# A change to a kernel

A Trainium2 kernel in raw Bass. Each change is traced through the code before it is run; then its result is given, and at the end why.

## The inputs

From the reference program:

~~~python
D_MODEL = 1024
BATCH = 1
SEQ = 128
DEPTH = 2
DEC_BATCH = 1
DEC_SEQ = 256
PAST_LEN = 128
GRID_W = 64
N_HEADS_NA = 8
HEAD_DIM_NA = 64
WIN_H = 8
WIN_W = 16
N_HEADS_MLA = 8
QK_NOPE_DIM = 64
QK_ROPE_DIM = 32
V_HEAD_DIM = 64
Q_LORA_RANK = 256
KV_LORA_RANK = 128
D_NA = N_HEADS_NA * HEAD_DIM_NA
D_MLA = N_HEADS_MLA * V_HEAD_DIM
D_MIX = D_NA + D_MLA
PROJ_SPLITS = (D_NA, 2 * D_NA, 3 * D_NA, 3 * D_NA + Q_LORA_RANK, 3 * D_NA + Q_LORA_RANK + KV_LORA_RANK)
D_IN_PROJ = 3 * D_NA + Q_LORA_RANK + KV_LORA_RANK + QK_ROPE_DIM
N_EXPERTS = 16
N_EXPERT_GROUPS = 4
EXPERTS_PER_GROUP = N_EXPERTS // N_EXPERT_GROUPS
GROUP_SCORE_K = 2
TOP_K = 2
D_EXPERT = 512
ROPE_THETA = 10000.0
RMS_EPS = 1e-6
Q_BLOCK = 128
NA_SCALE = HEAD_DIM_NA ** -0.5
MLA_SCALE = (QK_NOPE_DIM + QK_ROPE_DIM) ** -0.5
kernel_name = 'natten_mla_grouped_moe_prefix_dit'
~~~

The reference program's inputs, by name, type and shape:

~~~text
x_prompt: float32 [1, 128, 1024]
x_sample: float32 [1, 256, 1024]
cache_nat_k: float32 [1, 2, 128, 8, 64]
cache_nat_v: float32 [1, 2, 128, 8, 64]
cache_mla_ckv: float32 [1, 2, 128, 128]
cache_mla_krope: float32 [1, 2, 128, 32]
c: float32 [1, 1024]
c_ctx: float32 [1024]
norm1_g: float32 [2, 1024]
norm2_g: float32 [2, 1024]
w_ada: float32 [2, 1024, 6144]
b_ada: float32 [2, 6144]
w_in: float32 [2, 1024, 1952]
q_norm_g: float32 [2, 256]
w_uq: float32 [2, 256, 768]
kv_norm_g: float32 [2, 128]
w_ukv: float32 [2, 128, 1024]
rpb: float32 [2, 8, 15, 31]
w_out: float32 [2, 1024, 1024]
w_router: float32 [1024, 16]
b_router: float32 [16]
w_gate: float32 [2, 16, 1024, 512]
w_up: float32 [2, 16, 1024, 512]
w_down: float32 [2, 16, 512, 1024]
final_norm_g: float32 [1024]
~~~

## The kernel

This version passes the check below. Parts that the changes do not touch are left out, as marked.

~~~python
import numpy as np
import concourse.bass as bass
from concourse import mybir
from contextlib import ExitStack
P = 128
D = 1024
KD = D // P
CTX, LAT = 128, 256
TOK = CTX + LAT
NT = TOK // P
DEPTH = 2
HEADS, HD = 8, 64
ROPE = 32
QKD = HD + ROPE
RANK_Q, RANK_KV = 256, 128
D_NA = HEADS * HD
REST = RANK_Q + RANK_KV + ROPE
PAST = 128
GRID = 64
WIN_H, WIN_W = 8, 16
RPB_ROWS, RPB_COLS = 2 * WIN_H - 1, 2 * WIN_W - 1
E_ALL, GROUPS, E_GROUP = 16, 4, 4
F = 512
SLOT = 4096
NSLOT = 4
EPS = 1e-6
NA_SCALE = HD ** -0.5
MLA_SCALE = QKD ** -0.5
SEGS = ((0, CTX, 0), (CTX, TOK, 1))
ADA_EARLY = 4
W_REST, W_V, W_Q, W_K, W_UQ, W_UKV = 4, 5, 6, 7, 8, 9
ADA_LATE = 10
W_OUT = 18
W_MOE = 20
MAIN_SLOTS = W_MOE + GROUPS * 3 * E_GROUP
PASSES = GROUPS + 2
LAYER_SLOTS = W_MOE + PASSES * 3 * E_GROUP
assert W_MOE % NSLOT == 0 and (3 * E_GROUP) % NSLOT == 0
IT_REST, IT_V, IT_QK, IT_KOUT, IT_KC, IT_CQT, IT_CKVT, IT_KRT = 0, 3, 6, 14, 15, 16, 18, 19
IT_QM, IT_VM, IT_KM, IT_QMT, IT_OT, IT_HTOK, ITEMS = 20, 26, 30, 38, 46, 54, 60
UNITS = 24
STEPS = 512
MSTEPS = 32
SKEW = 512
SKEW_HEAD = P * (SKEW + 1)
OUT_DMAS = 4
C_ID, C_TRI, C_ONE, C_IOTA, C_MASK, C_COS, C_SIN, C_GIDX, C_N = 0, 128, 256, 384, 512, 576, 640, 704, 712
class Steps:
    def __init__(self, eng, sem, base):
        self.eng, self.sem, self.base, self.n = eng, sem, base, 0
    def did(self, ins):
        ins.then_inc(self.sem, 1)
        self.n += 1
    def sync(self):
        self.eng.wait_ge(self.sem, self.base + self.n)
    def close(self, share):
        assert self.n <= share, self.n
        if self.n < share:
            self.eng.sem_inc(self.sem, share - self.n)
def build(nc, a, outs, scratch, skewed):
    f32, i32 = mybir.dt.float32, mybir.dt.int32
    ALU, ACT, AX = mybir.AluOpType, mybir.ActivationFunctionType, mybir.AxisListType
    with ExitStack() as ctx:
        arena = ctx.enter_context(nc.sbuf_tensor("arena", [P, 53000], f32))
        top = [0]
        def take(n):
            at = top[0]
            top[0] += n
            assert top[0] <= 53000, top[0]
            return arena[:, at:at + n]
        def tiles(ap, n):
            return ap.rearrange("p (a b) -> p a b", a=n)
        ring = take(NSLOT * SLOT)
        xT = tiles(take(KD * TOK), KD)
        hT_flat = take(KD * TOK)
# ... lines 76 to 96 left out
        kr = tiles(take(4 * QKD), 4)
# ... lines 98 to 112 left out
        hidT = [tiles(latent_flat[:, 7940 + 512 * i:8452 + 512 * i], 4) for i in range(2)]
        consts = take(C_N)
        ident = consts[:, C_ID:C_ID + P]
        tri = consts[:, C_TRI:C_TRI + P]
        ones = consts[:, C_ONE:C_ONE + P]
        iota = consts[:, C_IOTA:C_IOTA + P]
        mask = consts[:, C_MASK:C_MASK + GRID]
        cos = tiles(consts[:, C_COS:C_COS + 64], 2)
        sin = tiles(consts[:, C_SIN:C_SIN + 64], 2)
        gidx = tiles(consts[:, C_GIDX:C_GIDX + 8], 2)
        w_r = tiles(take(KD * E_ALL), KD)
        b_r = take(E_ALL)
        rows = k_out[:, 0:3 * P]
        vec = tiles(take(3 * 66), 3)
        cond = take(16).rearrange("p (k s) -> p k s", k=8)
        cond_e = take(16)
        kvg = tiles(take(2 * P), 2)
        rstd = take(TOK)
        mod = take(96).rearrange("p (c k s) -> p c k s", c=6, k=KD)
        gain = take(32).rearrange("p (n k s) -> p n k s", n=2, k=KD)
        eps = take(1)
        stat = take(6)
        rstat = take(6)
        neg_max = take(8)
        sums = take(8)
        rsum = take(4)
        rope_t = take(256)
        pad = bias_flat[:, 0:RPB_ROWS * GRID]
        rt = tiles(take(12 * 48), 12)
        cmp = take(4 * 48)
        one_hot, rk1, slot_of = tiles(take(12), NT), tiles(take(12), NT), tiles(take(18), NT)
        gates4 = tiles(take(12), NT)
        small = tiles(take(8 * 8), 8)
        prod = tiles(take(12), NT)
        ctl_f = take(4)
        ctl = ctx.enter_context(nc.sbuf_tensor("ctl", [P, 4], i32))
        psum = ctx.enter_context(nc.psum_tensor("psum", [P, 8, 512], f32))
        bank = [psum[:, b, :] for b in range(8)]
        def sem(name):
            return ctx.enter_context(nc.semaphore(name))
        consts_in, rows_in, x_in, router_in, pad_in = (sem(n) for n in ("consts_in", "rows_in", "x_in", "router_in", "pad_in"))
        cache_in = sem("cache_in")
        pad_zero, skew_stored, pad_ready, rpb_stored, bias_in, bias_ready, kr_zero = (sem(n) for n in (
            "pad_zero", "skew_stored", "pad_ready", "rpb_stored", "bias_in", "bias_ready", "kr_zero"))
        x_ps, x_evac = sem("x_ps"), sem("x_evac")
        vec_ps, vec_ready, cond_ready, eps_ready = sem("vec_ps"), sem("vec_ready"), sem("cond_ready"), sem("eps_ready")
        cond_exp = sem("cond_exp")
        slot_full = [sem(f"slot_full{i}") for i in range(NSLOT)]
        slot_free = sem("slot_free")
        mod_ready = sem("mod_ready")
        sq_ready, ss_ps, std_ready, xn_ready, h_ready = (sem(n) for n in ("sq_ready", "ss_ps", "std_ready", "xn_ready", "h_ready"))
        item_ps, item_act, item_dve = sem("item_ps"), sem("item_act"), sem("item_dve")
        lora_stat, lora_norm, kr_ready, q_roped, kr_spread = (sem(n) for n in ("lora_stat", "lora_norm", "kr_ready", "q_roped", "kr_spread"))
        score_ps, max_ready, exp_ready, probT_ps, probT_act, probT_dve, o_ps, o_ready = (sem(n) for n in (
            "score_ps", "max_ready", "exp_ready", "probT_ps", "probT_act", "probT_dve", "o_ps", "o_ready"))
        wo_ps, x_updated = sem("wo_ps"), sem("x_updated")
        logit_ps, logit_exp, hot_ready, rank_ps, routed = (sem(n) for n in ("logit_ps", "logit_exp", "hot_ready", "rank_ps", "routed"))
        sel_ready, gather_ps, hg_act, hg_dve, selT_ps, selT_ready = (sem(n) for n in (
            "sel_ready", "gather_ps", "hg_act", "hg_dve", "selT_ps", "selT_ready"))
        tanh_ready, hid_ready, hidT_ps, hidT_ready, y_act, y_dve, scat_ps, scat_done = (sem(n) for n in (
# ... lines 173 to 175 left out
        out_free, stored_y = sem("out_free"), sem("stored_y")
        stored, y_ready, y_ps = sem("stored"), sem("y_ready"), sem("y_ps")
        block = ctx.enter_context(nc.Block())
        def item_free(eng, l, j):
            prev = j - 4
            s = item_act if j % 2 == 0 else item_dve
            if prev >= 0:
                eng.wait_ge(s, ITEMS // 2 * l + prev // 2 + 1)
        def item_wait(eng, l, j):
            eng.wait_ge(item_act if j % 2 == 0 else item_dve, ITEMS // 2 * l + j // 2 + 1)
        def passed(eng):
            eng.sem_inc(past, 1)
        def used(l, n):
            return LAYER_SLOTS * l + (NSLOT + n)
        def pass_used(l, p):
            return LAYER_SLOTS * l + 12 * p + (NSLOT + W_MOE)
        def slot(n):
            s = n % NSLOT
            return ring[:, s * SLOT:(s + 1) * SLOT]
        def overflow(eng, l, o, owned, body):
            used = eng.value_load(ctl[0:1, o:o + 1], min_val=0, max_val=1)
            with eng.If(used > 0):
                body()
            with eng.Else():
                for s, before, share in owned:
                    eng.wait_ge(s, before)
                    eng.sem_inc(s, share)
        @block.sync
        def _(sp):
            sp.dma_start(consts, a["consts"]).then_inc(consts_in, 16)
            sp.dma_start(tokx[:, 0, :], a["x_prompt"][0, :, :]).then_inc(x_in, 16)
            sp.dma_start(tokx[:, 1:3, :], a["x_sample"].rearrange("b (t p) d -> p (b t) d", p=P)).then_inc(x_in, 16)
            for i in range(NSLOT):
                sp.sem_inc(slot_free, 1)
            def load(l, n, dst, src, count=None):
                sp.wait_ge(slot_free, LAYER_SLOTS * l + (n if count is None else count) + 1)
                passed(sp)
                sp.dma_start(dst, src).then_inc(slot_full[n % NSLOT], 16)
            def cols(w, l, lo, hi):
                return w[bass.ds(l, 1), :, lo:hi].rearrange("a (k p) n -> p (a k) n", p=P)
            def expert_loads(l, group, first):
                seq = [("g", 0), ("u", 0), ("g", 1), ("u", 1), ("d", 0), ("g", 2), ("u", 2), ("d", 1),
                       ("g", 3), ("u", 3), ("d", 2), ("d", 3)]
                for i, (kind, e) in enumerate(seq):
                    w = {"g": a["w_gate"], "u": a["w_up"], "d": a["w_down"]}[kind]
                    src = w[bass.ds(l, 1), bass.ds(group * E_GROUP + e, 1), :, :].rearrange("a b (k p) n -> p (a b k) n", p=P)
                    load(l, i, slot(i).rearrange("p (k n) -> p k n", k=4 if kind == "d" else 8), src, first + i)
            with sp.Fori(0, DEPTH) as l:
                for n in range(ADA_EARLY):
                    load(l, n, tiles(slot(n), KD), cols(a["w_ada"], l, 512 * n, 512 * n + 512))
                load(l, W_REST, tiles(slot(W_REST)[:, 0:KD * REST], KD), cols(a["w_in"], l, 3 * D_NA, 3 * D_NA + REST))
                load(l, W_V, tiles(slot(W_V), KD), cols(a["w_in"], l, 2 * D_NA, 3 * D_NA))
                load(l, W_Q, tiles(slot(W_Q), KD), cols(a["w_in"], l, 0, D_NA))
                load(l, W_K, tiles(slot(W_K), KD), cols(a["w_in"], l, D_NA, 2 * D_NA))
                load(l, W_UQ, tiles(slot(W_UQ)[:, 0:2 * HEADS * QKD], 2), cols(a["w_uq"], l, 0, HEADS * QKD))
                load(l, W_UKV, tiles(slot(W_UKV)[:, 0:D], 1), cols(a["w_ukv"], l, 0, D))
                for i in range(8):
                    c = 512 * (ADA_EARLY + i)
                    load(l, ADA_LATE + i, tiles(slot(ADA_LATE + i), KD), cols(a["w_ada"], l, c, c + 512))
                for i in range(2):
                    load(l, W_OUT + i, tiles(slot(W_OUT + i), KD), cols(a["w_out"], l, 512 * i, 512 * i + 512))
                with sp.Fori(0, GROUPS) as p:
                    expert_loads(l, p, 12 * p + W_MOE)
                sp.wait_ge(routed, l + 1)
                passed(sp)
                for o in range(2):
                    p = GROUPS + o
                    group = sp.value_load(ctl[0:1, 2 + o:3 + o], min_val=0, max_val=GROUPS - 1)
                    owned = [(slot_full[s], 16 * (LAYER_SLOTS // NSLOT * l + (W_MOE + 12 * p) // NSLOT), 48) for s in range(NSLOT)]
                    overflow(sp, l, o, owned, lambda: expert_loads(l, group, W_MOE + 12 * p))
            for t in range(NT):
                sp.wait_ge(y_ready, t + 1)
                dst = outs[0][0, :, :] if t == 0 else outs[1][0, P * (t - 1):P * t, :]
                sp.dma_start(dst, tokx[:, t, :]).then_inc(stored_y, 16)
            sp.wait_ge(out_free, DEPTH + 1)
            sp.wait_ge(stored_y, 16 * NT)
        @block.gpsimd
        def _(pool):
            st = Steps(pool, pool_step, 0)
            pool.memset(pad[0:16, :], 0.0).then_inc(pad_zero, 1)
            pool.memset(kr[:, :, :], 0.0).then_inc(kr_zero, 1)
            pool.memset(rows[:, :], 0.0).then_inc(kr_zero, 1)
            pool.wait_ge(pad_zero, 1)
            padv = pad[0:16, :].rearrange("p (r c) -> p r c", r=RPB_ROWS)
            pool.dma_start(padv[:, :, 0:RPB_COLS], a["rpb"].rearrange("l h r c -> (l h) r c")).then_inc(pad_in, 16)
            pool.wait_ge(kr_zero, 2)
            for l in range(DEPTH):
                at = rows[:, P * l:P * l + P]
                pool.dma_start(at[0:48, :], a["b_ada"][l, :].rearrange("(r c) -> r c", c=P)).then_inc(rows_in, 16)
                pool.dma_start(at[48:56, :], a["norm1_g"][l, :].rearrange("(r c) -> r c", c=P)).then_inc(rows_in, 16)
                pool.dma_start(at[56:64, :], a["norm2_g"][l, :].rearrange("(r c) -> r c", c=P)).then_inc(rows_in, 16)
                pool.dma_start(at[64:66, :], a["q_norm_g"][l, :].rearrange("(r c) -> r c", c=P)).then_inc(rows_in, 16)
            at = rows[:, 2 * P:3 * P]
            pool.dma_start(at[0:8, :], a["c_ctx"].rearrange("(r c) -> r c", c=P)).then_inc(rows_in, 16)
            pool.dma_start(at[8:16, :], a["c"][0, :].rearrange("(r c) -> r c", c=P)).then_inc(rows_in, 16)
            pool.dma_start(at[16:24, :], a["final_norm_g"].rearrange("(r c) -> r c", c=P)).then_inc(rows_in, 16)
            pool.dma_start(w_r, a["w_router"].rearrange("(k p) e -> p k e", p=P)).then_inc(router_in, 16)
            pool.dma_start(b_r, a["b_router"].partition_broadcast(P)).then_inc(router_in, 16)
            for l in range(DEPTH):
                pool.dma_start(kvg[:, l, :], a["kv_norm_g"][l, :].partition_broadcast(P)).then_inc(router_in, 16)
            pool.wait_ge(pad_in, 16)
            pool.tensor_scalar(pad[0:16, :], pad[0:16, :], 1.0 / NA_SCALE, None, ALU.mult).then_inc(pad_ready, 1)
            pool.wait_ge(pad_ready, 1)
            pool.dma_start(scratch.ap(), pad[0:16, :]).then_inc(rpb_stored, 16)
            pool.wait_ge(rpb_stored, 16)
            pitch = RPB_ROWS * GRID
            for l in range(DEPTH):
                src = bass.AP(scratch, l * HEADS * pitch + 5 * GRID + WIN_W - P, [[0, P], [pitch, HEADS], [1, SKEW]])
                dst = bass.AP(skewed, l * HEADS * SKEW_HEAD, [[SKEW + 1, P], [SKEW_HEAD, HEADS], [1, SKEW]])
                pool.dma_start(dst, src).then_inc(skew_stored, 16)
            pool.wait_ge(skew_stored, 32)
            pool.wait_ge(consts_in, 16)
            pool.sem_inc(out_free, 1)
            pool.sem_inc(o_ready, 1)
            def skew_rows(l):
                v = skewed.ap()[bass.ds(l, 1), :, 0:P * SKEW].rearrange("l h (p n) -> p (l h) n", p=P)
                return v[:, :, P - 1:P - 1 + 6 * GRID]
            with pool.Fori(0, DEPTH) as l:
                st = Steps(pool, pool_step, 8 * l)
# ... lines 295 to 297 left out
                pool.dma_start(ckvn[:, 1, :], a["cache_mla_ckv"][0, bass.ds(l, 1), :, :].rearrange("l p d -> p (l d)")).then_inc(cache_in, 16)
                pool.dma_start(kr[:, 1, HD:QKD], a["cache_mla_krope"][0, bass.ds(l, 1), :, :].rearrange("l p d -> p (l d)")).then_inc(cache_in, 16)
                pool.dma_start(bias, skew_rows(l)).then_inc(bias_in, 16)
                pool.wait_ge(bias_in, 16 * l + 16)
                b4 = bias.rearrange("p h (j c) -> p (h j) c", c=GRID)
                pool.tensor_tensor(b4, b4, mask.unsqueeze(1).to_broadcast([P, HEADS * 6, GRID]), ALU.add).then_inc(bias_ready, 1)
                pool.wait_ge(bias_ready, l + 1)
                item_wait(pool, l, IT_KRT)
# ... lines 306 to 311 left out
                pool.dma_start(outs[4][0, bass.ds(l, 1), :, :].rearrange("l p d -> p (l d)"), ckvn[:, 0, :]).then_inc(stored, 16)
                pool.dma_start(outs[5][0, bass.ds(l, 1), :, :].rearrange("l p d -> p (l d)"), kr[:, 0, HD:QKD]).then_inc(stored, 16)
                pool.wait_ge(stored, 16 * OUT_DMAS * l + 16 * OUT_DMAS)
                pool.sem_inc(out_free, 1)
        def copy_out(eng, l, parity, lo, hi, dst, width=512, parts=P, scale=None, after=None):
            for j in range(lo, hi):
                if j % 2 != parity:
                    continue
                i = j - lo
                eng.wait_ge(item_ps, ITEMS * l + j + 1)
                w = width(i) if callable(width) else width
                out = dst(i)
                src = bank[j % 4][0:parts, 0:w]
                if len(out.shape) == 3:
                    src = src.rearrange("p (a b) -> p a b", a=out.shape[1])
                if parity == 0:
                    if scale is None:
                        ins = nc.scalar.activation(out, src, ACT.Copy)
                    else:
                        ins = nc.scalar.activation(out, src, ACT.Copy, scale=scale(i))
                    ins.then_inc(item_act, 1)
                else:
                    if scale is None:
                        ins = nc.vector.tensor_copy(out, src)
                    else:
                        ins = nc.vector.tensor_scalar(out, src, scale(i), None, ALU.mult)
                    ins.then_inc(item_dve, 1)
        def copies_projection(eng, l, parity):
            copy_out(eng, l, parity, IT_V, IT_QK, lambda i: vtok[:, i, :])
            copy_out(eng, l, parity, IT_QK, IT_KOUT, lambda i: qkT[:, i, :], width=TOK)
        def copies_latent(eng, l, parity):
            copy_out(eng, l, parity, IT_KOUT, IT_KC, lambda i: k_out)
            copy_out(eng, l, parity, IT_KC, IT_CQT, lambda i: kcT.rearrange("p a b -> p (a b)"))
            copy_out(eng, l, parity, IT_CQT, IT_CKVT, lambda i: cqT[:, i, :], width=TOK,
                     scale=lambda i: vec[:, bass.ds(l, 1), 64 + i:65 + i].rearrange("p a b -> p (a b)"))
            copy_out(eng, l, parity, IT_CKVT, IT_KRT, lambda i: ckvT)
            copy_out(eng, l, parity, IT_KRT, IT_QM, lambda i: krT[0:QKD, :], parts=QKD)
            copy_out(eng, l, parity, IT_QM, IT_VM, lambda i: qtok[:, i // 2, 512 * (i % 2):512 + 256 * (i % 2)],
                     width=lambda i: 512 - 256 * (i % 2))
        def copies_values(eng, l, parity):
            copy_out(eng, l, parity, IT_VM, IT_KM, lambda i: vm[:, i, :])
            copy_out(eng, l, parity, IT_KM, IT_QMT, lambda i: kmT[0:HD, i, :], parts=HD)
        def copies_q(eng, l, parity):
            copy_out(eng, l, parity, IT_QMT, IT_OT, lambda i: qmT[0:QKD, i, :], width=TOK, parts=QKD)
        def copies_o(eng, l, parity):
            copy_out(eng, l, parity, IT_OT, IT_HTOK, lambda i: hT[:, i, :], width=TOK)
        def copies_htok(eng, l, parity):
            copy_out(eng, l, parity, IT_HTOK, ITEMS, lambda i: htok[:, i // 2, 512 * (i % 2):512 * (i % 2) + 512])
        def unit(u):
            kind, r = divmod(u, 12)
            pair, t = divmod(r, 3)
            return kind, pair, t, (P if t == 0 else TOK)
        @block.tensor
        def _(pe):
# ... lines 366 to 368 left out
            for k in range(KD):
# ... lines 370 to 372 left out
                    ins = nc.tensor.transpose(bank[k % 2][:, P * t:P * t + P], tokx[:, t, P * k:P * k + P], ident)
                ins.then_inc(x_ps, 1)
            pe.wait_ge(rows_in, 16 * 11)
            for i in range(3):
                ins = nc.tensor.transpose(bank[2][:, P * i:P * i + 66], rows[0:66, P * i:P * i + P], ident[0:66, 0:66])
            ins.then_inc(vec_ps, 1)
            pe.wait_ge(cond_ready, 1)
            def loaded(l, n):
                pe.wait_ge(slot_full[n % NSLOT], 16 * (LAYER_SLOTS // NSLOT * l + n // NSLOT + 1))
            def release(l, items):
                pe.wait_ge(item_ps, ITEMS * l + items)
                pe.sem_inc(slot_free, 1)
            def norm(l, i):
                for k in range(KD):
                    pe.wait_ge(sq_ready, 2 * KD * l + KD * i + k + 1)
                    ins = nc.tensor.matmul(bank[4][:, 0:TOK], ones, hT[:, k, :], start=(k == 0), stop=(k == KD - 1))
                ins.then_inc(ss_ps, 1)
            def ada_piece(l, j, n):
                loaded(l, n)
                w = tiles(slot(n), KD)
                for m in range(4):
                    c = 2 * (4 * j + m)
                    for k in range(KD):
                        ins = nc.tensor.matmul(bank[7][:, c:c + 2], w[:, k, P * m:P * m + P], cond[:, k, :],
                                               start=(k == 0), stop=(k == KD - 1))
                ins.then_inc(slot_free, 1)
            def expert_pass(l, q, c0):
                def slot_ready(i):
                    pe.wait_ge(slot_full[i % NSLOT], 16 * (i // NSLOT + 1) + 16 * c0)
                pe.wait_ge(sel_ready, q + 1)
                pe.wait_ge(scat_done, 8 * q + 8)
                for half in range(2):
# ... lines 405 to 418 left out
                def gate_up(e, i):
                    for which in range(2):
                        slot_ready(i + which)
                        if which == 0:
                            pe.wait_ge(hid_ready, 4 * q + e + 2)
                        w = tiles(slot(i + which), KD)
                        for k in range(KD):
                            ins = nc.tensor.matmul(bank[2 + 2 * which + e % 2][:, :], hg[:, k, :], w[:, k, :],
                                                   start=(k == 0), stop=(k == KD - 1))
                        ins.then_inc(slot_free, 1)
                def down(e, i):
                    pe.wait_ge(hid_ready, 4 * q + e + 4)
# ... lines 431 to 443 left out
                    for half in range(2):
                        for c in range(4):
                            ins = nc.tensor.matmul(bank[half][:, :], hidT[e % 2][:, c, :], w[:, c, 512 * half:512 * half + 512],
                                                   start=(e == 0 and c == 0), stop=(e == 3 and c == 3))
                    ins.then_inc(slot_free, 1)
                gate_up(0, 0)
                gate_up(1, 2)
# ... lines 451 to 458 left out
                for k in range(KD):
# ... lines 460 to 463 left out
                    nc.tensor.matmul(bank[6 + k % 2][:, 0:TOK], y_sb[:, P * k:P * k + P], selT[:, 0:TOK],
                                     start=True, stop=True).then_inc(scat_ps, 1)
            with pe.Fori(0, DEPTH) as l:
                norm(l, 0)
                for j in range(ADA_EARLY):
                    ada_piece(l, j, j)
                loaded(l, W_REST)
                w = tiles(slot(W_REST)[:, 0:KD * REST], KD)
                for t in range(NT):
                    item_free(pe, l, IT_REST + t)
                    for k in range(KD):
                        if t == 0:
                            pe.wait_ge(h_ready, 2 * KD * l + k + 1)
# ... lines 477 to 543 left out
                for m in range(4):
                    item_free(pe, l, IT_VM + m)
                    nc.tensor.matmul(bank[(IT_VM + m) % 4][:, :].rearrange("p (h d) -> p h d", h=HEADS), ckvT[:, P * m:P * m + P],
                                     wkv[:, :, 1, :], start=True, stop=True).then_inc(item_ps, 1)
                for h in range(HEADS):
                    item_free(pe, l, IT_KM + h)
# ... lines 550 to 582 left out
                for u in range(UNITS + 1):
# ... lines 584 to 593 left out
                        scores(u + 2)
                    if u >= 1:
                        w = u - 1
                        kind, pair, t, n = unit(w)
                        if w >= 1:
                            pe.wait_ge(o_ready, UNITS * l + w + 1)
                        for i in range(2):
                            pe.wait_ge(probT_act if i == 0 else probT_dve, UNITS * l + w + 1)
                            h = 2 * pair + i
                            for c in range(n // P):
                                if kind == 0:
                                    v = vtok[:, 0, HD * h:HD * h + HD] if t == 0 else (
                                        vc[:, HD * h:HD * h + HD] if c == 0 else vtok[:, c, HD * h:HD * h + HD])
                                else:
                                    v = vm[:, 0 if t == 0 else 1 + c, HD * h:HD * h + HD]
                                ins = nc.tensor.matmul(bank[6][:, HD * i:HD * i + HD], probT[:, w % 2, i, P * c:P * c + P], v,
                                                       start=(c == 0), stop=(c == n // P - 1))
                        ins.then_inc(o_ps, 1)
                    if u % 3 == 2:
                        j = u // 3
                        if j == 0:
                            pe.wait_ge(mod_ready, 2 * l + 1)
                        ada_piece(l, ADA_EARLY + j, ADA_LATE + j)
                pe.wait_ge(o_ready, UNITS * l + UNITS + 1)
                for k in range(KD):
                    item_free(pe, l, IT_OT + k)
                    for t in range(NT):
                        ins = nc.tensor.transpose(bank[(IT_OT + k) % 4][:, P * t:P * t + P], otok[:, t, P * k:P * k + P], ident)
                    ins.then_inc(item_ps, 1)
                for half in range(2):
# ... lines 624 to 686 left out
        @block.scalar
        def _(act):
            act.wait_ge(vec_ready, 1)
            nc.scalar.activation(cond_e, vec[:, 2, 0:16], ACT.Exp, scale=-1.0).then_inc(cond_exp, 1)
            act.wait_ge(eps_ready, 1)
            act.wait_ge(x_evac, KD)
            def norm(l, i):
                n = 2 * l + i
                for k in range(KD):
                    nc.scalar.activation(hT[:, k, :], xT[:, k, :], ACT.Square).then_inc(sq_ready, 1)
                act.wait_ge(ss_ps, n + 1)
                nc.scalar.activation(rstd, bank[4][:, 0:TOK], ACT.Sqrt, bias=eps, scale=1.0 / D).then_inc(std_ready, 1)
            def modulate(l, i):
                act.wait_ge(mod_ready, 2 * l + 1 + i)
                for k in range(KD):
                    act.wait_ge(xn_ready, 2 * KD * l + KD * i + k + 1)
                    for lo, hi, s in SEGS:
                        ins = nc.scalar.activation(hT[:, k, lo:hi], xn[:, k, lo:hi], ACT.Identity,
                                                   bias=mod[:, 3 * i, k, s:s + 1], scale=gain[:, i, k, s:s + 1])
                    ins.then_inc(h_ready, 1)
            def expert_pass(q, c0):
                act.wait_ge(gather_ps, 2 * q + 1)
                nc.scalar.activation(hg[:, 0:4, :], bank[6].rearrange("p (k n) -> p k n", k=4), ACT.Copy).then_inc(hg_act, 1)
                def hidden_T(e):
                    act.wait_ge(hidT_ps, 4 * q + e + 1)
                    nc.scalar.activation(hidT[e % 2], bank[6 + (e + 1) % 2].rearrange("p (k n) -> p k n", k=4),
                                         ACT.Copy).then_inc(hidT_ready, 1)
                for e in range(E_GROUP):
                    act.wait_ge(slot_free, c0 + (1, 3, 6, 9)[e])
                    act.wait_ge(hid_ready, 4 * q + e + 3)
                    nc.scalar.activation(th, bank[2 + e % 2], ACT.Tanh, scale=0.5).then_inc(tanh_ready, 1)
                    if e >= 1:
                        hidden_T(e - 1)
                hidden_T(E_GROUP - 1)
                act.wait_ge(slot_free, c0 + 12)
                nc.scalar.activation(y_sb[:, 0:512], bank[0], ACT.Copy).then_inc(y_act, 1)
            with act.Fori(0, DEPTH) as l:
                st = Steps(act, act_step, STEPS * l)
                act.wait_ge(out_free, l + 1)
                act.wait_ge(scat_done, 8 * PASSES * l + 8)
                norm(l, 0)
                modulate(l, 0)
                copy_out(act, l, 0, IT_REST, IT_V, lambda i: rest[:, i, :], width=REST)
                copy_out(act, l, 0, IT_V, IT_QK, lambda i: vtok[:, i, :])
                for t in range(NT):
                    item_wait(act, l, IT_REST + t)
                    nc.scalar.activation(cqn[:, t, :], rest[:, t, 0:RANK_Q], ACT.Square, accum_out=stat[:, t:t + 1])
                    ckt = 0 if t == 0 else t + 1
# ... lines 735 to 755 left out
                for u in range(UNITS):
                    n = unit(u)[3]
                    if u + 1 < UNITS:
                        exps(u + 1)
                    act.wait_ge(probT_ps, 2 * UNITS * l + 2 * u + 1)
                    if u >= 2:
                        act.wait_ge(o_ps, UNITS * l + u - 1)
                    nc.scalar.activation(probT[:, u % 2, 0, 0:n], bank[4][:, 0:n], ACT.Copy).then_inc(probT_act, 1)
                copies_o(act, l, 0)
                act.wait_ge(x_updated, 8 * l + 8)
                norm(l, 1)
                modulate(l, 1)
                act.wait_ge(logit_ps, l + 1)
                nc.scalar.activation(rt[:, 0, :], bank[5][:, 0:48], ACT.Exp, scale=-1.0).then_inc(logit_exp, 1)
                copies_htok(act, l, 0)
# ... lines 771 to 781 left out
            for i in range(0, 2 * NT, 2):
# ... lines 783 to 785 left out
                if i >= 1:
                    act.wait_ge(x_evac, KD + i)
                nc.scalar.activation(tokx[:, i // 2, 0:512], bank[0], ACT.Copy).then_inc(x_evac, 1)
        @block.vector
        def _(dve):
            v = nc.vector
            v.memset(eps, EPS).then_inc(eps_ready, 1)
            for k in range(KD):
                dve.wait_ge(x_ps, k + 1)
                v.tensor_copy(xT[:, k, :], bank[k % 2][:, 0:TOK]).then_inc(x_evac, 1)
            dve.wait_ge(vec_ps, 1)
            v.tensor_copy(vec, bank[2][:, 0:3 * P].rearrange("p (a b) -> p a b", a=3)[:, :, 0:66]).then_inc(vec_ready, 1)
            st = Steps(dve, dve_step, 0)
            dve.wait_ge(cond_exp, 1)
            st.did(v.tensor_scalar(cond_e, cond_e, 1.0, None, ALU.add))
            st.sync()
            st.did(v.reciprocal(cond_e, cond_e))
            st.sync()
            v.tensor_tensor(cond.rearrange("p k s -> p s k"), vec[:, 2, 0:16].rearrange("p (s k) -> p s k", s=2),
                            cond_e.rearrange("p (s k) -> p s k", s=2), ALU.mult).then_inc(cond_ready, 1)
            st.close(STEPS)
            dve.sem_inc(hid_ready, 3)
            dve.sem_inc(scat_done, 8)
            def norm(l, i, final=False):
                n = 2 * l + i
                dve.wait_ge(std_ready, n + 1)
                st.did(v.reciprocal(rstd, rstd))
                st.sync()
                for k in range(KD):
                    if final:
                        v.scalar_tensor_tensor(hT[:, k, :], xT[:, k, :], vec[:, 2, 16 + k:17 + k], rstd, ALU.mult,
                                               ALU.mult).then_inc(h_ready, 1)
                    else:
                        v.tensor_tensor(xn[:, k, :], xT[:, k, :], rstd, ALU.mult).then_inc(xn_ready, 1)
            def rope(x, t, heads):
                c = cos[:, t - 1, :].unsqueeze(1).to_broadcast([P, heads, ROPE])
# ... lines 822 to 832 left out
            def ranks(s, n, width, out):
                cv = cmp[:, 0:4 * n * width].rearrange("p (j g e) -> p j g e", j=width, g=n)
                for j in range(width):
                    if j:
                        st.did(v.tensor_tensor(cv[:, j, :, 0:j], s[:, :, j:j + 1].to_broadcast([P, n, j]), s[:, :, 0:j], ALU.is_gt))
                    st.did(v.tensor_tensor(cv[:, j, :, j:width], s[:, :, j:j + 1].to_broadcast([P, n, width - j]), s[:, :, j:width], ALU.is_ge))
                st.sync()
                st.did(v.tensor_reduce(out, cmp[:, 0:width * n * width].rearrange("p (j r) -> p r j", j=width), AX.X, ALU.add))
                st.sync()
            def route(l):
# ... lines 843 to 847 left out
                def do(ins):
                    st.did(ins)
                    st.sync()
                def rows4(x):
                    return x.rearrange("p (g e) -> p g e", e=4)
# ... lines 853 to 899 left out
                v.tensor_copy(ctl[:, :], ctl_f).then_inc(routed, 1)
            def expert_pass(q, c0, col):
                ms = Steps(dve, dve_mstep, MSTEPS * q)
                dve.wait_ge(selT_ps, q + 1)
                for t in range(NT):
                    ins = v.tensor_scalar(sel_m[:, t, :], iota, col(t), None, ALU.is_equal)
                ins.then_inc(sel_ready, 1)
                dve.wait_ge(gather_ps, 2 * q + 2)
                v.tensor_copy(hg[:, 4:8, :], bank[7].rearrange("p (k n) -> p k n", k=4)).then_inc(hg_dve, 1)
                dve.wait_ge(selT_ps, q + 2)
                v.tensor_copy(selT, bank[6][:, 0:TOK + 4]).then_inc(selT_ready, 1)
                for e in range(E_GROUP):
                    dve.wait_ge(tanh_ready, 4 * q + e + 1)
                    ms.did(v.scalar_tensor_tensor(t1, th, 1.0, bank[2 + e % 2], ALU.add, ALU.mult))
                    ms.sync()
                    if e == 0:
                        dve.wait_ge(selT_ready, q + 1)
                    dve.wait_ge(slot_free, c0 + (2, 4, 7, 10)[e])
                    if e >= 2:
                        dve.wait_ge(hidT_ps, 4 * q + e - 1)
                    v.scalar_tensor_tensor(hid[e % 2], t1, selT[:, TOK + e:TOK + e + 1], bank[4 + e % 2], ALU.mult,
                                           ALU.mult).then_inc(hid_ready, 1)
                dve.wait_ge(slot_free, c0 + 12)
                v.tensor_copy(y_sb[:, 512:1024], bank[1]).then_inc(y_dve, 1)
                for k in range(KD):
                    dve.wait_ge(scat_ps, 8 * q + k + 1)
                    for lo, hi, s in SEGS:
                        ins = v.scalar_tensor_tensor(xT[:, k, lo:hi], bank[6 + k % 2][:, lo:hi], mod[:, 5, k, s:s + 1], xT[:, k, lo:hi],
                                                     ALU.mult, ALU.add)
                    ins.then_inc(scat_done, 1)
                ms.close(MSTEPS)
            def modulation(l, c0, c1):
                n = (c1 - c0) * KD
                b = vec[:, bass.ds(l, 1), KD * c0:KD * c1].rearrange("p a b -> p (a b)").unsqueeze(2).to_broadcast([P, n, 2])
                st.did(v.tensor_tensor(mod[:, c0:c1, :, :].rearrange("p c k s -> p (c k) s"),
                                       bank[7][:, 2 * KD * c0:2 * KD * c1].rearrange("p (m s) -> p m s", s=2), b, ALU.add))
            def gains(l, i):
                g = vec[:, bass.ds(l, 1), 48 + 8 * i:56 + 8 * i].rearrange("p a b -> p (a b)")
                st.sync()
                v.scalar_tensor_tensor(gain[:, i, :, :], mod[:, 1 + 3 * i, :, :], 1.0, g.unsqueeze(2).to_broadcast([P, KD, 2]),
                                       ALU.add, ALU.mult).then_inc(mod_ready, 1)
            with dve.Fori(0, DEPTH) as l:
                st = Steps(dve, dve_step, STEPS * l + STEPS)
                dve.wait_ge(out_free, l + 1)
                norm(l, 0)
                dve.wait_ge(slot_free, used(l, ADA_EARLY))
                modulation(l, 0, 2)
                gains(l, 0)
                copy_out(dve, l, 1, IT_REST, IT_V, lambda i: rest[:, i, :], width=REST)
                copy_out(dve, l, 1, IT_V, IT_QK, lambda i: vtok[:, i, :])
                copy_out(dve, l, 1, IT_QK, IT_KOUT, lambda i: qkT[:, i, :], width=TOK)
                dve.wait_ge(lora_stat, l + 1)
                st.did(v.reciprocal(rstat, rstat))
                st.sync()
                for t in range(NT):
                    kt = 0 if t == 0 else t + 1
                    st.did(v.tensor_copy(kr[:, kt, HD:QKD], rest[:, t, RANK_Q + RANK_KV:REST]))
                    st.did(v.tensor_scalar(cqn[:, t, :], rest[:, t, 0:RANK_Q], rstat[:, t:t + 1], None, ALU.mult))
                    st.did(v.scalar_tensor_tensor(ckvn[:, kt, :], rest[:, t, RANK_Q:RANK_Q + RANK_KV], rstat[:, 3 + t:4 + t],
# ... lines 959 to 1004 left out
                        st.did(v.reciprocal(rsum[:, c:c + 2], sums[:, cs:cs + 2]))
                        st.sync()
                        dve.wait_ge(o_ps, UNITS * l + w + 1)
                        v.tensor_tensor(otok[:, t, 512 * kind + P * pair:512 * kind + P * pair + P].rearrange("p (i d) -> p i d", i=2),
                                        bank[6][:, 0:P].rearrange("p (i d) -> p i d", i=2),
                                        rsum[:, c:c + 2].unsqueeze(2).to_broadcast([P, 2, HD]), ALU.mult).then_inc(o_ready, 1)
                dve.wait_ge(slot_free, used(l, ADA_LATE + 8))
                modulation(l, 2, 6)
                gains(l, 1)
                copies_o(dve, l, 1)
                dve.wait_ge(mod_ready, 2 * l + 2)
                for k in range(KD):
                    dve.wait_ge(wo_ps, 8 * l + k + 1)
                    for lo, hi, s in SEGS:
                        ins = v.scalar_tensor_tensor(xT[:, k, lo:hi], bank[4 + k % 2][:, lo:hi], mod[:, 2, k, s:s + 1], xT[:, k, lo:hi],
                                                     ALU.mult, ALU.add)
                    ins.then_inc(x_updated, 1)
                dve.wait_ge(x_updated, 8 * l + 8)
# ... lines 1023 to 1043 left out
_INS = ["x_prompt", "x_sample", "cache_nat_k", "cache_nat_v", "cache_mla_ckv", "cache_mla_krope", "c", "c_ctx", "norm1_g",
        "norm2_g", "w_ada", "b_ada", "w_in", "q_norm_g", "w_uq", "kv_norm_g", "w_ukv", "rpb", "w_out", "w_router",
        "b_router", "w_gate", "w_up", "w_down", "final_norm_g"]
_OUTS = [(1, CTX, D), (1, LAT, D), (1, DEPTH, CTX, HEADS, HD), (1, DEPTH, CTX, HEADS, HD), (1, DEPTH, CTX, RANK_KV),
         (1, DEPTH, CTX, ROPE)]
def _constants():
# ... lines 1050 to 1057 left out
    inside = (key[None] >= lo[:, None]) & (key[None] < lo[:, None] + WIN_W)
    c[:, C_MASK:C_MASK + GRID] = np.where(inside, 0.0, -1e30)
    half = ROPE // 2
    freqs = (1.0 / (10000.0 ** (np.arange(0, half, 2, dtype=np.float32) / half))).astype(np.float32)
    for t in range(2):
        tok = np.arange(P) + P * t
        for ax, pos in enumerate((tok // GRID, tok % GRID)):
            ang = pos.astype(np.float32)[:, None] * freqs
            at = 32 * t + 16 * ax
            c[:, C_COS + at:C_COS + at + 16] = np.concatenate([np.cos(ang), np.cos(ang)], 1)
            c[:, C_SIN + at:C_SIN + at + 16] = np.concatenate([-np.sin(ang), np.sin(ang)], 1)
    c[:, C_GIDX:C_GIDX + 8] = np.arange(8) % 4
    return c
def kernel(**inputs):
    import concourse.bacc as bacc
    from concourse.bass_utils import run_bass_kernel_spmd as run
    nc = bacc.Bacc("TRN2", target_bir_lowering=False, num_devices=1)
    f32 = mybir.dt.float32
    arrays = {"in_" + n: np.ascontiguousarray(inputs[n]) for n in _INS}
    arrays["in_consts"] = _constants()
    args = {n: nc.dram_tensor("in_" + n, arrays["in_" + n].shape, f32, kind="ExternalInput").ap() for n in _INS + ["consts"]}
    outs = [nc.dram_tensor(f"out_{i}", shape, f32, kind="ExternalOutput").ap() for i, shape in enumerate(_OUTS)]
    skewed = nc.dram_tensor("bias_skewed", (DEPTH, HEADS, SKEW_HEAD), f32, kind="Internal")
    scratch = nc.dram_tensor("bias_padded", (DEPTH * HEADS, RPB_ROWS * GRID), f32, kind="Internal")
    build(nc, args, outs, scratch, skewed)
    r = run(nc, [arrays], core_ids=[0])
    return tuple(r.results[0][f"out_{i}"] for i in range(len(_OUTS)))
~~~

## The check

Each version is built for the chip and then run in the instruction-level simulator with its race detector on. The run must end, and the outputs must be finite and agree with the reference within bounds. A version can fail by a data race, a semaphore race, a deadlock, NaN or inf, wrong values, a read of memory that it has not written, or a refusal by the build. The simulator fills memory that was never written with NaN and refuses most reads of bytes that still belong to an earlier tile.

## Change 1, to the kernel above

~~~diff
--- before.py
+++ after.py
@@ -44,7 +44,10 @@
 SKEW = 512
 SKEW_HEAD = P * (SKEW + 1)
 OUT_DMAS = 4
-C_ID, C_TRI, C_ONE, C_IOTA, C_MASK, C_COS, C_SIN, C_GIDX, C_N = 0, 128, 256, 384, 512, 576, 640, 704, 712
+COND_COLS = 32
+MOD_AT = 128
+ADA_PIECES = 12
+C_ID, C_TRI, C_ONE, C_IOTA, C_MASK, C_COS, C_SIN, C_GIDX, C_FOLD, C_N = 0, 128, 256, 384, 512, 576, 640, 704, 712, 714
 class Steps:
     def __init__(self, eng, sem, base):
         self.eng, self.sem, self.base, self.n = eng, sem, base, 0
@@ -61,12 +64,12 @@
     f32, i32 = mybir.dt.float32, mybir.dt.int32
     ALU, ACT, AX = mybir.AluOpType, mybir.ActivationFunctionType, mybir.AxisListType
     with ExitStack() as ctx:
-        arena = ctx.enter_context(nc.sbuf_tensor("arena", [P, 53000], f32))
+        arena = ctx.enter_context(nc.sbuf_tensor("arena", [P, 53200], f32))
         top = [0]
         def take(n):
             at = top[0]
             top[0] += n
-            assert top[0] <= 53000, top[0]
+            assert top[0] <= 53200, top[0]
             return arena[:, at:at + n]
         def tiles(ap, n):
             return ap.rearrange("p (a b) -> p a b", a=n)
@@ -120,12 +123,15 @@
         cos = tiles(consts[:, C_COS:C_COS + 64], 2)
         sin = tiles(consts[:, C_SIN:C_SIN + 64], 2)
         gidx = tiles(consts[:, C_GIDX:C_GIDX + 8], 2)
+        fold = consts[:, C_FOLD:C_FOLD + 2]
         w_r = tiles(take(KD * E_ALL), KD)
         b_r = take(E_ALL)
         rows = k_out[:, 0:3 * P]
         vec = tiles(take(3 * 66), 3)
         cond = take(16).rearrange("p (k s) -> p k s", k=8)
         cond_e = take(16)
+        cond_wide = tiles(take(KD * COND_COLS), KD)
+        ada_rows = take(512)
         kvg = tiles(take(2 * P), 2)
         rstd = take(TOK)
         mod = take(96).rearrange("p (c k s) -> p c k s", c=6, k=KD)
@@ -136,7 +142,7 @@
         neg_max = take(8)
         sums = take(8)
         rsum = take(4)
-        rope_t = take(256)
+        rope_t = rstd[:, 0:256]
         pad = bias_flat[:, 0:RPB_ROWS * GRID]
         rt = tiles(take(12 * 48), 12)
         cmp = take(4 * 48)
@@ -157,6 +163,7 @@
         x_ps, x_evac = sem("x_ps"), sem("x_evac")
         vec_ps, vec_ready, cond_ready, eps_ready = sem("vec_ps"), sem("vec_ready"), sem("cond_ready"), sem("eps_ready")
         cond_exp = sem("cond_exp")
+        cond_zero, ada_ps, ada_rows_ready, fold_ps = sem("cond_zero"), sem("ada_ps"), sem("ada_rows_ready"), sem("fold_ps")
         slot_full = [sem(f"slot_full{i}") for i in range(NSLOT)]
         slot_free = sem("slot_free")
         mod_ready = sem("mod_ready")
@@ -252,23 +259,25 @@
         @block.gpsimd
         def _(pool):
             st = Steps(pool, pool_step, 0)
-            pool.memset(pad[0:16, :], 0.0).then_inc(pad_zero, 1)
-            pool.memset(kr[:, :, :], 0.0).then_inc(kr_zero, 1)
+            pool.sem_inc(out_free, 1)
             pool.memset(rows[:, :], 0.0).then_inc(kr_zero, 1)
-            pool.wait_ge(pad_zero, 1)
-            padv = pad[0:16, :].rearrange("p (r c) -> p r c", r=RPB_ROWS)
-            pool.dma_start(padv[:, :, 0:RPB_COLS], a["rpb"].rearrange("l h r c -> (l h) r c")).then_inc(pad_in, 16)
-            pool.wait_ge(kr_zero, 2)
+            pool.wait_ge(kr_zero, 1)
+            at = rows[:, 2 * P:3 * P]
+            pool.dma_start(at[0:8, :], a["c_ctx"].rearrange("(r c) -> r c", c=P)).then_inc(rows_in, 16)
+            pool.dma_start(at[8:16, :], a["c"][0, :].rearrange("(r c) -> r c", c=P)).then_inc(rows_in, 16)
+            pool.dma_start(at[16:24, :], a["final_norm_g"].rearrange("(r c) -> r c", c=P)).then_inc(rows_in, 16)
             for l in range(DEPTH):
                 at = rows[:, P * l:P * l + P]
                 pool.dma_start(at[0:48, :], a["b_ada"][l, :].rearrange("(r c) -> r c", c=P)).then_inc(rows_in, 16)
                 pool.dma_start(at[48:56, :], a["norm1_g"][l, :].rearrange("(r c) -> r c", c=P)).then_inc(rows_in, 16)
                 pool.dma_start(at[56:64, :], a["norm2_g"][l, :].rearrange("(r c) -> r c", c=P)).then_inc(rows_in, 16)
                 pool.dma_start(at[64:66, :], a["q_norm_g"][l, :].rearrange("(r c) -> r c", c=P)).then_inc(rows_in, 16)
-            at = rows[:, 2 * P:3 * P]
-            pool.dma_start(at[0:8, :], a["c_ctx"].rearrange("(r c) -> r c", c=P)).then_inc(rows_in, 16)
-            pool.dma_start(at[8:16, :], a["c"][0, :].rearrange("(r c) -> r c", c=P)).then_inc(rows_in, 16)
-            pool.dma_start(at[16:24, :], a["final_norm_g"].rearrange("(r c) -> r c", c=P)).then_inc(rows_in, 16)
+            pool.memset(pad[0:16, :], 0.0).then_inc(pad_zero, 1)
+            pool.memset(kr[:, :, :], 0.0).then_inc(kr_zero, 1)
+            pool.wait_ge(pad_zero, 1)
+            padv = pad[0:16, :].rearrange("p (r c) -> p r c", r=RPB_ROWS)
+            pool.dma_start(padv[:, :, 0:RPB_COLS], a["rpb"].rearrange("l h r c -> (l h) r c")).then_inc(pad_in, 16)
+            pool.wait_ge(kr_zero, 2)
             pool.dma_start(w_r, a["w_router"].rearrange("(k p) e -> p k e", p=P)).then_inc(router_in, 16)
             pool.dma_start(b_r, a["b_router"].partition_broadcast(P)).then_inc(router_in, 16)
             for l in range(DEPTH):
@@ -285,7 +294,6 @@
                 pool.dma_start(dst, src).then_inc(skew_stored, 16)
             pool.wait_ge(skew_stored, 32)
             pool.wait_ge(consts_in, 16)
-            pool.sem_inc(out_free, 1)
             pool.sem_inc(o_ready, 1)
             def skew_rows(l):
                 v = skewed.ap()[bass.ds(l, 1), :, 0:P * SKEW].rearrange("l h (p n) -> p (l h) n", p=P)
@@ -376,7 +384,8 @@
             for i in range(3):
                 ins = nc.tensor.transpose(bank[2][:, P * i:P * i + 66], rows[0:66, P * i:P * i + P], ident[0:66, 0:66])
             ins.then_inc(vec_ps, 1)
-            pe.wait_ge(cond_ready, 1)
+            pe.wait_ge(cond_ready, 2)
+            pe.wait_ge(router_in, 64)
             def loaded(l, n):
                 pe.wait_ge(slot_full[n % NSLOT], 16 * (LAYER_SLOTS // NSLOT * l + n // NSLOT + 1))
             def release(l, items):
@@ -390,12 +399,19 @@
             def ada_piece(l, j, n):
                 loaded(l, n)
                 w = tiles(slot(n), KD)
+                pe.wait_ge(ada_rows_ready, ADA_PIECES * l + j)
+                for k in range(KD):
+                    at = COND_COLS * (k % 4)
+                    ins = nc.tensor.matmul(bank[7][at:at + COND_COLS, :], cond_wide[:, k, :], w[:, k, :], start=(k < 4), stop=(k >= 4))
+                ins.then_inc(ada_ps, 1)
+                pe.wait_ge(ada_ps, ADA_PIECES * l + j + 1)
+                pe.sem_inc(slot_free, 1)
+            def ada_fold(l, j):
+                pe.wait_ge(ada_rows_ready, ADA_PIECES * l + j + 1)
                 for m in range(4):
-                    c = 2 * (4 * j + m)
-                    for k in range(KD):
-                        ins = nc.tensor.matmul(bank[7][:, c:c + 2], w[:, k, P * m:P * m + P], cond[:, k, :],
-                                               start=(k == 0), stop=(k == KD - 1))
-                ins.then_inc(slot_free, 1)
+                    c = MOD_AT + 2 * (4 * j + m)
+                    ins = nc.tensor.matmul(bank[6][:, c:c + 2], ada_rows[:, P * m:P * m + P], fold, start=True, stop=True)
+                ins.then_inc(fold_ps, 1)
             def expert_pass(l, q, c0):
                 def slot_ready(i):
                     pe.wait_ge(slot_full[i % NSLOT], 16 * (i // NSLOT + 1) + 16 * c0)
@@ -467,6 +483,9 @@
                 norm(l, 0)
                 for j in range(ADA_EARLY):
                     ada_piece(l, j, j)
+                    if j >= 1:
+                        ada_fold(l, j - 1)
+                ada_fold(l, ADA_EARLY - 1)
                 loaded(l, W_REST)
                 w = tiles(slot(W_REST)[:, 0:KD * REST], KD)
                 for t in range(NT):
@@ -597,6 +616,8 @@
                         kind, pair, t, n = unit(w)
                         if w >= 1:
                             pe.wait_ge(o_ready, UNITS * l + w + 1)
+                        if u % 3 == 0:
+                            ada_fold(l, ADA_EARLY + u // 3 - 1)
                         for i in range(2):
                             pe.wait_ge(probT_act if i == 0 else probT_dve, UNITS * l + w + 1)
                             h = 2 * pair + i
@@ -611,8 +632,6 @@
                         ins.then_inc(o_ps, 1)
                     if u % 3 == 2:
                         j = u // 3
-                        if j == 0:
-                            pe.wait_ge(mod_ready, 2 * l + 1)
                         ada_piece(l, ADA_EARLY + j, ADA_LATE + j)
                 pe.wait_ge(o_ready, UNITS * l + UNITS + 1)
                 for k in range(KD):
@@ -690,6 +709,10 @@
             nc.scalar.activation(cond_e, vec[:, 2, 0:16], ACT.Exp, scale=-1.0).then_inc(cond_exp, 1)
             act.wait_ge(eps_ready, 1)
             act.wait_ge(x_evac, KD)
+            def copy_rows(l, j):
+                act.wait_ge(ada_ps, ADA_PIECES * l + j + 1)
+                act.wait_ge(fold_ps, ADA_PIECES * l + j)
+                nc.scalar.activation(ada_rows, bank[7], ACT.Copy).then_inc(ada_rows_ready, 1)
             def norm(l, i):
                 n = 2 * l + i
                 for k in range(KD):
@@ -725,6 +748,8 @@
                 act.wait_ge(out_free, l + 1)
                 act.wait_ge(scat_done, 8 * PASSES * l + 8)
                 norm(l, 0)
+                for j in range(ADA_EARLY):
+                    copy_rows(l, j)
                 modulate(l, 0)
                 copy_out(act, l, 0, IT_REST, IT_V, lambda i: rest[:, i, :], width=REST)
                 copy_out(act, l, 0, IT_V, IT_QK, lambda i: vtok[:, i, :])
@@ -761,6 +786,8 @@
                     if u >= 2:
                         act.wait_ge(o_ps, UNITS * l + u - 1)
                     nc.scalar.activation(probT[:, u % 2, 0, 0:n], bank[4][:, 0:n], ACT.Copy).then_inc(probT_act, 1)
+                    if u % 3 == 2:
+                        copy_rows(l, ADA_EARLY + u // 3)
                 copies_o(act, l, 0)
                 act.wait_ge(x_updated, 8 * l + 8)
                 norm(l, 1)
@@ -790,6 +817,7 @@
         def _(dve):
             v = nc.vector
             v.memset(eps, EPS).then_inc(eps_ready, 1)
+            v.memset(cond_wide, 0.0).then_inc(cond_zero, 1)
             for k in range(KD):
                 dve.wait_ge(x_ps, k + 1)
                 v.tensor_copy(xT[:, k, :], bank[k % 2][:, 0:TOK]).then_inc(x_evac, 1)
@@ -803,6 +831,9 @@
             st.sync()
             v.tensor_tensor(cond.rearrange("p k s -> p s k"), vec[:, 2, 0:16].rearrange("p (s k) -> p s k", s=2),
                             cond_e.rearrange("p (s k) -> p s k", s=2), ALU.mult).then_inc(cond_ready, 1)
+            dve.wait_ge(cond_zero, 1)
+            dve.wait_ge(cond_ready, 1)
+            v.tensor_copy(cond_wide[:, :, 0:2], cond).then_inc(cond_ready, 1)
             st.close(STEPS)
             dve.sem_inc(hid_ready, 3)
             dve.sem_inc(scat_done, 8)
@@ -932,17 +963,18 @@
                 n = (c1 - c0) * KD
                 b = vec[:, bass.ds(l, 1), KD * c0:KD * c1].rearrange("p a b -> p (a b)").unsqueeze(2).to_broadcast([P, n, 2])
                 st.did(v.tensor_tensor(mod[:, c0:c1, :, :].rearrange("p c k s -> p (c k) s"),
-                                       bank[7][:, 2 * KD * c0:2 * KD * c1].rearrange("p (m s) -> p m s", s=2), b, ALU.add))
+                                       bank[6][:, MOD_AT + 2 * KD * c0:MOD_AT + 2 * KD * c1].rearrange("p (m s) -> p m s", s=2), b, ALU.add))
             def gains(l, i):
                 g = vec[:, bass.ds(l, 1), 48 + 8 * i:56 + 8 * i].rearrange("p a b -> p (a b)")
                 st.sync()
                 v.scalar_tensor_tensor(gain[:, i, :, :], mod[:, 1 + 3 * i, :, :], 1.0, g.unsqueeze(2).to_broadcast([P, KD, 2]),
                                        ALU.add, ALU.mult).then_inc(mod_ready, 1)
+            dve.wait_ge(router_in, 64)
             with dve.Fori(0, DEPTH) as l:
                 st = Steps(dve, dve_step, STEPS * l + STEPS)
                 dve.wait_ge(out_free, l + 1)
                 norm(l, 0)
-                dve.wait_ge(slot_free, used(l, ADA_EARLY))
+                dve.wait_ge(fold_ps, ADA_PIECES * l + ADA_EARLY)
                 modulation(l, 0, 2)
                 gains(l, 0)
                 copy_out(dve, l, 1, IT_REST, IT_V, lambda i: rest[:, i, :], width=REST)
@@ -1008,7 +1040,7 @@
                         v.tensor_tensor(otok[:, t, 512 * kind + P * pair:512 * kind + P * pair + P].rearrange("p (i d) -> p i d", i=2),
                                         bank[6][:, 0:P].rearrange("p (i d) -> p i d", i=2),
                                         rsum[:, c:c + 2].unsqueeze(2).to_broadcast([P, 2, HD]), ALU.mult).then_inc(o_ready, 1)
-                dve.wait_ge(slot_free, used(l, ADA_LATE + 8))
+                dve.wait_ge(fold_ps, ADA_PIECES * l + ADA_PIECES)
                 modulation(l, 2, 6)
                 gains(l, 1)
                 copies_o(dve, l, 1)
@@ -1067,6 +1099,8 @@
             c[:, C_COS + at:C_COS + at + 16] = np.concatenate([np.cos(ang), np.cos(ang)], 1)
             c[:, C_SIN + at:C_SIN + at + 16] = np.concatenate([-np.sin(ang), np.sin(ang)], 1)
     c[:, C_GIDX:C_GIDX + 8] = np.arange(8) % 4
+    for s in range(2):
+        c[s::COND_COLS, C_FOLD + s] = 1.0
     return c
 def kernel(**inputs):
     import concourse.bacc as bacc
~~~

### Trace

1. Hunks in order.
- Constants: `COND_COLS`, `MOD_AT`, `ADA_PIECES`, and a two-column `C_FOLD`.
- Arena grows to 53200 floats. `fold`, `cond_wide` (256 floats) and `ada_rows` (512) are new. `rope_t` becomes `rstd[:, 0:256]`.
- Semaphores `cond_zero, ada_ps, ada_rows_ready, fold_ps` are new.
- Pool: `out_free` is incremented first, row DMAs come before the pad and `kr` memsets.
- PE: waits `cond_ready` 2 and `router_in` 64. `ada_piece` writes bank 7 in four partition groups, `ada_fold` writes bank 6. The `mod_ready` wait goes.
- ACT: `copy_rows`, four early and eight in the unit loop.
- DVE: `cond_wide` memset and copy, `router_in` wait, `fold_ps` waits in place of `slot_free`, `modulation` reads bank 6.
- `_constants`: fold ones.

2. Space. 53200*4 = 212,800 bytes, and `ctl` adds 16: 212,816, within about 208 KiB. Takes grow by 2+256+512-256 = 514 floats. The previous sum sits partly in omitted lines, so the assertion cannot be evaluated. The allocation itself fits the usable size that the Trainium skill's SBUF page gives.

3. Do the new matmuls accumulate correctly? `start=(k < 4), stop=(k >= 4)`, `at = COND_COLS * (k % 4)`: k=0..3 start at partitions 0, 32, 64, 96; k=4..7 add there. Each output is 32 partitions by 512 fp32, one full bank. The Trainium skill's PSUM page says a first matmul clears bits over the bank times the quadrants written, so k=3 leaves quadrant 0's bits set and k=4 adds. Its TensorE page allows output starts 0/32/64/96. `cond_wide` is fully zeroed, then columns 0:2 filled, so all 128 partitions of bank 7 are finite.

4. Does the fold give the old numbers? `c[s::COND_COLS, C_FOLD + s] = 1.0` marks partitions s, 32+s, 64+s, 96+s. `ada_rows[:, P * m:P * m + P]` as stationary yields a [128, 2] sum of four partials, at column 128+2*(4j+m). For j=11, m=3 that is 222:224. `modulation(l, 0, 2)` reads 128:160, `(l, 2, 6)` reads 160:224. The layout agrees. The array's initial fill is omitted; the other columns are assigned in the same array.

5. `cond_wide` ordering: memset increments `cond_zero`; DVE waits for it and for `cond_ready` 1 before the copy, which brings `cond_ready` to 2. PE waits for 2. No other increment exists.

6. Bank 7 and `ada_rows`, early loop at l=0. Piece 0 waits rows-ready 0, sets `ada_ps` 1; ACT copies, rows-ready 1. Piece 1 waits 1; fold 0 waits 1, sets `fold_ps` 1. ACT copy 1 waits `ada_ps` 2 and `fold_ps` 1. Piece 2 waits rows-ready 2, and so on to fold 3, `fold_ps` 4. Neither buffer is overwritten before its reader ends. At l=1, piece 0 waits 12, already reached; expert readers of bank 7 are behind `scat_done`, which ACT awaits before the squares that PE's `norm` needs.

7. Could the unit loop deadlock? Pieces are at PE u=2,5,...,23; folds at u=3,6,...,24. For u=2: ACT copies probT 2, then waits `ada_ps` 5, which PE reaches at the end of its u=2 after output of unit 1. That output needs probT 1, already issued by ACT at u=1. PE u=3 then waits rows-ready 5, given by that copy. ACT already issued `exps(3)` at u=2, before the copy. Last: ACT u=23 waits `ada_ps` 12 and `fold_ps` 11 (fold 10 ran at u=21); PE u=24 waits rows-ready 12. The bodies of `exps` and `scores` are omitted; the visible order has no cycle.

8. Bank 6 sharing: can a fold collide with DVE reading attention output? At u=3, w=2, PE first waits `o_ready` 3, meaning the initial one plus units 0 and 1; the fold follows. At u=24 it waits 24, units 0 to 22. The fold precedes both `i` groups, so no accumulation is open when its start clears bits. Attention uses columns 0:128; clearing bits retains the modulation data.

9. The removed `mod_ready` wait: could output of unit 0 write bank 6 while DVE runs the early `modulation`? That output waits `probT_dve`, and DVE earlier ran `gains`, whose `st.sync()` waits for modulation's completion. Closed. The late read waits `fold_ps` 12l+12 after DVE's last unit; the next printed writer of bank 6 is the expert gather, behind `sel_ready`, which DVE gives later.

10. `slot_free`: PE waits `ada_ps` for its last matmul and then does `sem_inc`; one increment per piece, as before. PE matmuls complete in order, so earlier increments have arrived. Counts seen by SP and the experts are unchanged.

11. Early `out_free`: what did it cover? `kr` memset versus DVE's `kr[:, kt, HD:QKD]`: DVE waits `router_in` 64, exactly four DMAs, all issued after pool's wait on `kr_zero` 2. That also covers `kvg`, `b_r`, `w_r`; PE waits likewise. The first `kr_zero` wait of 1 can only be the rows memset, since the `kr` memset is issued later. `rows_in` still totals 11*16.

12. Constants: DVE waits `x_ps`, produced by PE transposes using `ident`; PE's first wait is in omitted lines 366 to 368, but those transposes never relied on `out_free`. The pad lies in `bias_flat`. In the old code bias DMAs already followed the `out_free` increment, apart from waits in omitted lines 295 to 297, so printed lines show no new alias.

13. Pool's initial `o_ready` now comes later relative to ACT and DVE. Could unit 0's increment precede it? PE's wait of 2 would still need both, since unit 1 cannot finish before PE passes. No ambiguous count arises.

14. `rope_t` over `rstd`: DVE ropes after its own `norm(l, 0)`. ACT's next write to `rstd` follows `x_updated` 8l+8, signalled by DVE after rope. ACT's `norm(l, 0)` write precedes `std_ready`, which DVE awaits. 256 fits in 384.

15. Forecast: no fault stands in the printed lines. The riskiest new access is the fold's write to bank 6 beside DVE's output reads, closed against the reads of the earlier units by `pe.wait_ge(o_ready, UNITS * l + w + 1)`; residual risk is in the unseen arena total and aliases. A pass is expected.

Verdict before the run: it passes the check (chance of passing: 80 in 100).

### Result

The version passed the check. It also gave the right result on a Trainium2 chip.

## Why change 1 passed

A near version failed with a data race:

~~~text
PsumBankConflict: PSUM bank conflict (core 0): DVE READ(psum) and the earlier PE WRITE(psum) both use PSUM bank 6, partitions 0-31, and nothing orders them: the earlier instruction is PE instruction #327 and engine DVE is only synchronized with PE instructions through #323.
Prior Instruction I-1375 :  PE Matmult out=[dt.float32@psum_set+3238:[[4096, 128], [1, 2]]] in=[dt.float32@arena_set+50248:[[53200, 128], [1, 2]], dt.float32@arena_set+51264:[[53200, 128], [1, 128]]] start_tensor_calc=True stop_tensor_calc=True tile_size=(128, 128) tile_position=(0, 0)  update:S[fold_ps]++1
[cut]
~~~

From that version to this one:

~~~diff
--- before.py
+++ after.py
@@ -617,4 +617,6 @@
                         if w >= 1:
                             pe.wait_ge(o_ready, UNITS * l + w + 1)
+                        if u % 3 == 0:
+                            ada_fold(l, ADA_EARLY + u // 3 - 1)
                         for i in range(2):
                             pe.wait_ge(probT_act if i == 0 else probT_dve, UNITS * l + w + 1)
@@ -632,6 +634,4 @@
                         j = u // 3
                         ada_piece(l, ADA_EARLY + j, ADA_LATE + j)
-                    if u % 3 == 0 and u >= 3:
-                        ada_fold(l, ADA_EARLY + u // 3 - 1)
                 pe.wait_ge(o_ready, UNITS * l + UNITS + 1)
                 for k in range(KD):
~~~

The weakest place is bank 6. In the unit loop PE writes both the attention output and the folds there, while DVE reads `bank[6][:, 0:P]` for `otok`. Different columns do not help: the Trainium skill's PSUM page counts a collision per bank and quadrant.

Two waits enclose each fold. `pe.wait_ge(o_ready, UNITS * l + w + 1)` stands before it: at u=3, w=2 it needs 3, so the reads of units 0 and 1 are done. The fold is issued before unit w's output matmuls, whose last one carries `ins.then_inc(o_ps, 1)`. DVE reads only after `dve.wait_ge(o_ps, UNITS * l + w + 1)`. The TensorE page states that matmuls complete in order, so that count covers the fold too.

The near version issued `ada_fold` after that increment. Its message fits: output offset 3238 is bank 6, column 166 = 128 + 2*(4*4+3), so j=4, m=3, the fold of u=3. PE #327 is then the last of four fold matmuls, and DVE was synchronized through #323. The DVE read is likely unit 2's `otok` multiply; the message does not name it.

The trace in hindsight. The forecast was right. Step 8 decided it, but gave half the reason: it ordered the fold after earlier reads and noted that it precedes both `i` groups, without saying that unit w's `o_ps` therefore covers it against unit w's own read.

One sentence of step 9 is not fully shown by the printed lines, though its conclusion holds: "That output waits `probT_dve`". In the printed output lines only i=1 has that wait; the i=0 matmul's own wait there is `probT_act`. The printed `item_free(pe, l, IT_VM + m)` closes it: odd items wait for `item_dve`, and DVE's copies follow `gains`.

Step 9's gather writes, step 12's first PE wait and step 14's rope rested on left-out lines. The pass settles the arena total and shows no alias fault in the simulator.

To carry over. When new matmuls share a PSUM bank and quadrant with results that another engine reads, check both sides: they must follow the wait for the previous read and precede or carry an increment that the next read waits for, even if the columns differ.
